# A change to a kernel

A Trainium2 kernel in Tile. Each change is traced through the code before it is run; then its result is given, and at the end why.

## The inputs

From the reference program:

~~~python
D_MODEL = 1024
BATCH = 1
SEQ = 512
DEPTH = 2
A_HEADS = 8
A_HEAD_DIM = 64
A_WIDTH = A_HEADS * A_HEAD_DIM
A_DECAY_LORA = 64
A_ICLR_LORA = 64
A_GATE_LORA = 128
A_GN_EPS = 64e-5
A_SIZES = (A_WIDTH, A_WIDTH, A_WIDTH, A_DECAY_LORA, A_ICLR_LORA, A_GATE_LORA)
A_COLS = sum(A_SIZES)
B_HEADS = 4
B_KEY_DIM = 64
B_VAL_DIM = 128
B_KEY_WIDTH = B_HEADS * B_KEY_DIM
B_VAL_WIDTH = B_HEADS * B_VAL_DIM
B_GATE_LORA = 16
B_GATE_TAU = 16.0
B_CHUNK = 64
B_NORM_EPS = 1e-5
B_SIZES = (B_KEY_WIDTH, B_KEY_WIDTH, B_VAL_WIDTH, B_VAL_WIDTH, B_GATE_LORA)
B_COLS = sum(B_SIZES)
EVEN_COLS = A_COLS + B_COLS
EVEN_OUT = A_WIDTH + B_VAL_WIDTH
C_HEADS = 8
C_HEAD_DIM = 128
C_WIDTH = C_HEADS * C_HEAD_DIM
C_IDX_HEADS = 4
C_IDX_DIM = 64
C_INDEX_TOPK = 256
C_QBLOCK = 128
C_SIZES = (C_WIDTH, C_HEAD_DIM, C_HEAD_DIM, C_IDX_HEADS * C_IDX_DIM, C_IDX_DIM, C_IDX_HEADS)
ODD_COLS = sum(C_SIZES)
ROPE_THETA = 10000.0
N_EXPERTS = 16
N_GROUPS = 4
TOP_K = 2
D_EXPERT = 256
LN_EPS = 1e-5
~~~

The reference program's inputs, by name, type and shape:

~~~text
x: float32 [1, 512, 1024]
w_in_even: float32 [1, 1024, 3344]
a_mu: float32 [1, 1792]
a_w0: float32 [1, 512]
a_w2: float32 [1, 64, 512]
a_a0: float32 [1, 512]
a_a2: float32 [1, 64, 512]
a_g2: float32 [1, 128, 512]
a_kk_scale: float32 [1, 512]
a_ka_scale: float32 [1, 512]
a_r_k: float32 [1, 8, 64]
a_gn_g: float32 [1, 512]
a_gn_b: float32 [1, 512]
b_gate_w2: float32 [1, 16, 256]
b_gate_b: float32 [1, 256]
b_norm_g: float32 [1, 512]
w_out_even: float32 [1, 1024, 1024]
w_in_odd: float32 [1, 1024, 1604]
c_ik_ln_g: float32 [1, 64]
c_ik_ln_b: float32 [1, 64]
w_out_odd: float32 [1, 1024, 1024]
ln1_g: float32 [2, 1024]
ln1_b: float32 [2, 1024]
ln2_g: float32 [2, 1024]
ln2_b: float32 [2, 1024]
router_w: float32 [1024, 16]
router_bias: float32 [16]
exp_w_gate: float32 [2, 16, 1024, 256]
exp_w_up: float32 [2, 16, 1024, 256]
exp_w_down: float32 [2, 16, 256, 1024]
~~~

## The kernel

This version passes the check below. Parts that the changes do not touch are left out, as marked.

~~~python
import math
from contextlib import ExitStack
import numpy as np
import concourse.bass as bass
import concourse.tile as tile
from concourse import mybir
from concourse._compat import with_exitstack
F32 = mybir.dt.float32
F32R = mybir.dt.float32r
I32 = mybir.dt.int32
BF16 = mybir.dt.bfloat16
AF = mybir.ActivationFunctionType
ALU = mybir.AluOpType
AX = mybir.AxisListType
PSUM = bass.MemoryType.PSUM
DRAM = bass.MemoryType.DRAM
P = 128
T = 512
# ... lines 19 to 29 stand in the diff
LN_EPS = 1e-5
PC_MU, PC_W0, PC_A0, PC_KK, PC_KA, PC_RK, PC_GNG, PC_GNB, PC_GB, PC_NG = 0, 14, 18, 22, 26, 30, 34, 38, 42, 44
NPRM = 48
# ... lines 33 to 38 left out
def split_hi_lo(nc, hi, lo, src):
    return (nc.scalar.copy(hi, src),
            nc.vector.tensor_tensor(lo, src, hi.bitcast(F32), op=ALU.subtract))
# ... lines 42 to 44 left out
    nc.tensor.matmul(out, al, bh, start=False, stop=stop)
def layer0_mixers(tc, k, I, dbg):
    nc = tc.nc
# ... lines 48 to 55 stand in the diff
        NV1, NV2, NSM, NSV, NCH = 13, 4, 3, 2, 1
        prm = cst.tile([P, NPRM], F32, name="prm")
        nc.sync.dma_start(prm, I["prm"])
# ... lines 59 to 62 left out
        xh = xp.tile([P, KC, T], F32R, name="xh", tag="xh")
        xl = xp.tile([P, KC, T], F32R, name="xl", tag="xl")
        first = k.w.get(I["w0"][0], cut=2)
        for c in range(KC):
            xr = vp.tile([P, T], F32, name="xr", tag="v", bufs=NV1)
            nc.sync.dma_start(xr, I["xT"][c * P:(c + 1) * P, :])
            split_hi_lo(nc, xh[:, c], xl[:, c], xr)
        def proj_cm(blk, ncol=P):
            wh, wl = (z[:, 0:KC * ncol].rearrange("p (k c) -> p k c", k=KC)
                      for z in (k.w.get(I["w0x"] if ncol < P else I["w0"][blk], KC * ncol) if blk else first))
            o = ps.tile([P, T], F32, name="pj", tag="pj", bufs=2)
            for c in range(KC):
                mm3(nc, o[:ncol], wh[:, c, :ncol], wl[:, c, :ncol], xh[:, c], xl[:, c], c == 0, c == KC - 1)
            return o
        def shifted(blk, dst):
            o = proj_cm(blk)
            tmp = pm.tile([P, T + 1], F32, name="shtmp", tag="shtmp")
            nc.gpsimd.memset(tmp[:, 0:1], 0.0)
            nc.scalar.activation(tmp[:, 1:T + 1], o, AF.Copy, scale=col(PC_MU, blk))
            nc.vector.scalar_tensor_tensor(dst, o, mcol(PC_MU, blk), tmp[:, 0:T], op0=ALU.mult, op1=ALU.add)
        xwa = pm.tile([P, T], F32, name="xwa", tag="xwa", bufs=1)
        shifted(0, xwa)
        xg = pm.tile([P, T], F32, name="xg", tag="xg", bufs=1)
        shifted(1, xg)
        if dbg:
            dbg("pm_xwa", xwa); dbg("pm_xg", xg)
# ... lines 89 to 96 left out
        rst = cload("c_rst", [P, T])
# ... lines 98 to 105 left out
        nc.scalar.activation(xg, xg, AF.Sigmoid)
        V = lambda name: vp.tile([P, T], F32, name=name, tag="v", bufs=NV1)
        V2 = lambda name: v2p.tile([P, T], F32, name=name, tag="v2", bufs=NV2)
        SM = lambda name, shape=(P, T): ps.tile(list(shape), F32, name=name, tag="sm", bufs=NSM)
        SV = lambda name, shape=(P, T): ps.tile(list(shape), F32, name=name, tag="sv", bufs=NSV)
        tt, stt, ts = nc.vector.tensor_tensor, nc.vector.scalar_tensor_tensor, nc.vector.tensor_scalar
# ... lines 112 to 118 left out
        def spread(small, n, V=V, SM=SM, eng=nc.gpsimd):
            w = V("sprd").rearrange("p (i e d) -> p i e d", i=NT, e=n)
            eng.tensor_copy(w, small.unsqueeze(3).to_broadcast([P, NT, n, P // n]))
            o = SM("sp")
            for i in range(NT):
# ... lines 124 to 129 stand in the diff
            nc.scalar.activation(sg, zp, AF.Sigmoid, bias=col(PC_W0, p))
            ap_ = SM("ap")
            mm(ap_, wa2[64:128, p * P:(p + 1) * P], xwa[64:128], start=True, stop=True)
# ... lines 133 to 148 left out
            pp = rp.tile([P, 8, 65], F32, name="pp", tag="pp")
# ... lines 150 to 156 left out
            ar = rp.tile([P, NT, 2, P], F32, name="ar", tag="ar")
# ... lines 158 to 184 left out
            AQ = rp.tile([P, 8, 256], F32, name="AQ", tag="AQ")
            R = rp.tile([P, NT, 2, P], F32, name="R", tag="R")
            TK = rp.tile([P, NT, 3, P], F32, name="TK", tag="TK")
# ... lines 188 to 242 left out
        def rwkv_solve(d):
            p, AQ, R, TK, xbd, ar, pp, yks, bon = (d[n] for n in ("p", "AQ", "R", "TK", "xbd", "ar", "pp", "yks", "bon"))
            U = sp.tile([P, NT, 2, P], F32, name="U", tag="U")
            for e in range(2):
# ... lines 247 to 259 left out
                z2 = SV("z2", (P, NT, P))
# ... lines 261 to 298 left out
            yp = SV("yp")
# ... lines 300 to 396 left out
        def gla_out():
# ... lines 398 to 404 left out
            for h in range(4):
# ... lines 406 to 413 left out
                if dbg:
                    dbg(f"yb{h}", k.y[:, 4 + h])
        st = [None] * 4
        for tok in L0_ORDER.split():
            if tok[0] == "p":
                st[int(tok[1])] = rwkv_pair(int(tok[1]))
            elif tok[0] == "s":
                rwkv_solve(st[int(tok[1])])
            elif tok[0] == "h":
                gla_heads(int(tok[1]))
            elif tok == "v":
                gla_v()
            elif tok == "c":
                k.constants(V)
            elif tok == "w":
                es2.close()
# ... lines 430 to 432 left out
def behind(tc, a, b, wait=False):
    c, r = mybir.DependencyClass, mybir.DependencyReason
    info = mybir.DependencyInfo(c.Sync, r.DATA) if wait else mybir.DependencyInfo(c.NoSync, r.DATA)
# ... lines 436 to 454 stand in the diff
            if self.flight and len(self.loads) >= self.flight:
                behind(self.tc, ld, self.loads[-self.flight], wait=True)
            self.loads.append(ld)
# ... lines 458 to 464 stand in the diff
    v = pool.tile(shape, F32, name=tag + "v", tag=tag + "v")
    nc.vector.tensor_scalar(v, src, scale, eps, op0=ALU.mult, op1=ALU.add)
# ... lines 467 to 479 left out
    for hf in range(2):
# ... lines 481 to 490 left out
def ln_root(nc, sm, mv, v, y, _=None):
# ... lines 492 to 496 left out
def out_proj_ln(tc, k, L, sm, hp, proj, g, b, order):
    nc = tc.nc
    gw, gs, bw = k.gw[L]
    stt = nc.vector.scalar_tensor_tensor
    B, R, HT, LG = {}, {}, {}, {}
# ... lines 502 to 506 left out
    def turn(i, hf):
        if hf == 0:
            HT[i] = hp.tile([P, KC, P], F32, name="hT", tag="hT")
        tp = k.ps.tile([P, 4, P], F32, name="htp", tag="sm", bufs=3)
        for c in range(4):
            cc = hf * 4 + c
            nc.tensor.transpose(tp[:, c], k.h[:, i, cc * P:(cc + 1) * P], k.ident)
        k.turned = nc.scalar.copy(HT[i][:, hf * 4:hf * 4 + 4], tp)
# ... lines 515 to 520 left out
        R[i] = ln_root(nc, sm, *m)
# ... lines 522 to 524 left out
        k.late = [nc.scalar.activation(t, k.eps, AF.Sigmoid)]
# ... lines 526 to 541 left out
    def rest():
# ... lines 543 to 555 left out
        def late():
# ... lines 557 to 559 left out
    before = None
    for i, hf in order:
# ... lines 562 to 587 left out
    for L in range(2):
# ... lines 589 to 597 left out
def route(nc, k, rp, sm, hp, lg, rest, dbg=None):
    tt, stt, ts = nc.vector.tensor_tensor, nc.vector.scalar_tensor_tensor, nc.vector.tensor_scalar
    R = lambda name, *sh, dt=F32: sm.tile([P] + list(sh), dt, name=name, bufs=1)
    K = lambda name, *sh, dt=F32: k.rp.tile([P] + list(sh), dt, name=name, tag=name)
# ... lines 602 to 607 left out
    pr = R("rpr", 16, 6)
# ... lines 609 to 611 left out
    gs = R("rgs", NT, 4)
    nc.vector.tensor_reduce(gs.rearrange("p i g -> p (i g)"), pr, axis=AX.X, op=ALU.max)
    gm, ing = R("rgm", NT, 1), R("ring", NT, 4)
    nc.vector.tensor_reduce(gm, gs, axis=AX.X, op=ALU.max)
    tt(ing, gs, gm.to_broadcast([P, NT, 4]), op=ALU.is_equal)
    tt(ing, ing, k.desc[:, None, 12:16].to_broadcast([P, NT, 4]), op=ALU.mult)
    nc.vector.tensor_reduce(gm, ing, axis=AX.X, op=ALU.max)
    tt(ing, ing, gm.to_broadcast([P, NT, 4]), op=ALU.not_equal)
    selm = R("rselm", NT, 16)
# ... lines 621 to 623 left out
    m8, r2, r1 = R("rm8", NT, 8), R("rr2", NT, 16), R("rr1", NT, 16)
# ... lines 625 to 629 left out
    M = R("rM", NT, 16, dt=BF16)
    ts(M, r2, BIG, None, op0=ALU.is_equal)
    cum = k.ps.tile([P, NT + 1, 16], F32, name="cum", tag="ch", bufs=1)
    for i in range(NT + 1):
        for j in range(min(i + 1, NT)):
            nc.tensor.matmul(cum[:, i], k.tri if j == i else k.ones, M[:, j], start=j == 0, stop=j == min(i, NT - 1))
# ... lines 636 to 639 left out
    OH = R("roh", 2, NT, 16)
    ts(OH[:, 0], r1, BIG, None, op0=ALU.is_equal)
    stt(OH[:, 1], r2, BIG, OH[:, 0], op0=ALU.is_equal, op1=ALU.subtract)
    L = K("rL", 2, NT, 3, 16, dt=F32R)
    tt(L[:, :, :, 0], OH, k.tok1.unsqueeze(3).to_broadcast([P, 2, NT, 16]), op=ALU.mult)
# ... lines 645 to 653 stand in the diff
            nc.tensor.matmul(lst[:, a:b].rearrange("p a e -> p (a e)"), E[:, n // NT, n % NT],
                             L[:, n // NT, n % NT, a:b].rearrange("p a e -> p (a e)"), start=n == 0, stop=n == 7)
    lists(0, 1)
    tgt = K("rtgt", 16, dt=I32)
    ts(tgt, lst[:, 0], 1024.0, None, op0=ALU.add)
    gv, den, gf = R("rgv", 2, NT, 1), R("rden", NT, 1), R("rgf", 2, NT, 16)
    tt(tmp, s[:, None].to_broadcast([P, 2, NT, 16]), OH, op=ALU.mult)
    nc.vector.tensor_reduce(gv, tmp, axis=AX.X, op=ALU.add)
    tt(den, gv[:, 0], gv[:, 1], op=ALU.add)
    ts(den, den, ALPHA, None, op0=ALU.mult)
# ... lines 664 to 666 left out
    nc.scalar.copy(L[:, :, :, 1], gf)
    tt(L[:, :, :, 2], gf, L[:, :, :, 1].bitcast(F32), op=ALU.subtract)
    lists(1, 3)
    dl = K("rdl", NT, 2)
    for i in range(NT):
        ts(dl[:, i], lst[:, 0, 14:16], 1024.0 - P * i, None, op0=ALU.add)
# ... lines 673 to 684 stand in the diff
def overflow_lists(nc, k, rp):
    tt, stt, ts = nc.vector.tensor_tensor, nc.vector.scalar_tensor_tensor, nc.vector.tensor_scalar
    rk, Lr, cnt = k.route[:3]
    R = lambda name, *sh, dt=F32: rp.tile([P] + list(sh), dt, name=name)
    LB = R("oLB", 2, 3, 16)
    fl = R("ofl", 3, 16)
    for b in range(3):
        lst = k.ps.tile([P, 3, 16], F32, name="olst", tag="sm", bufs=3)
        n_ = 0
        for q in range(2):
            for i in range(NT):
                d = rp.tile([P, 1], F32, name="od", tag="od", bufs=2)
                ts(d, rk[:, q, i], -128.0 * (b + 1), None, op0=ALU.add)
                e_ = rp.tile([P, P], F32R, name="re", tag="re", bufs=2)
                ts(e_, k.iota, d, None, op0=ALU.is_equal)
# ... lines 700 to 704 left out
        ts(fl[:, b], cnt, 128.0 * (b + 1), None, op0=ALU.is_gt)
    f48 = fl.rearrange("p b e -> p (b e)")
    zero, inc, oh = R("ozero", 48), R("oinc", 48), R("ooh", 48)
    nc.vector.memset(zero, 0.0)
    nc.vector.tensor_tensor_scan(inc, f48, zero, 0.0, op0=ALU.add, op1=ALU.add)
    ecol = R("oecol", 3, 16)
    ts(ecol, k.desc[:, None, :].to_broadcast([P, 3, 16]), -1.0, 16.0, op0=ALU.mult, op1=ALU.add)
    tmp = R("otmp", 48)
    V = R("oV", 3, 7)
    srcs = [LB[:, 0].rearrange("p b e -> p (b e)"), LB[:, 1].rearrange("p b e -> p (b e)"), ecol.rearrange("p b e -> p (b e)")]
    for n in range(7):
        stt(oh, inc, float(n + 1), f48, op0=ALU.is_equal, op1=ALU.mult)
        for j, v in enumerate(srcs):
            tt(tmp, v, oh, op=ALU.mult)
            nc.vector.tensor_reduce(V[:, j, n:n + 1], tmp, axis=AX.X, op=ALU.add)
    tgt, ex = R("otgt", 7, dt=I32), R("oex", 7, dt=I32)
    ts(tgt, V[:, 0], 1024.0, None, op0=ALU.add)
    nc.vector.tensor_copy(ex, V[:, 2])
    return tgt, V[:, 1], ex
def overflow_block(nc, k, I, L, xp, hp, yp, xg, tgt, gate, ex, n):
    tt, stt = nc.vector.tensor_tensor, nc.vector.scalar_tensor_tensor
    e = nc.sync.value_load(ex[0:1, n:n + 1], min_val=0, max_val=15)
    nc.gpsimd.indirect_dma_start(out=xg, out_offset=None, in_=k.hD,
                                 in_offset=bass.IndirectOffsetOnAxis(ap=tgt[:, n:n + 1], axis=0),
                                 bounds_check=T - 1, oob_is_err=False)
    xT = xp.tile([P, KC, P], F32, name="oxT", tag="xgh")
    for hf in range(2):
        tp = k.ps.tile([P, 4, P], F32, name="oxtp", tag="sm", bufs=3)
        for c in range(4):
            cc = hf * 4 + c
            nc.tensor.transpose(tp[:, c], xg[:, cc * P:(cc + 1) * P], k.ident)
        nc.scalar.copy(xT[:, hf * 4:hf * 4 + 4], tp)
    gu = k.ps.tile([P, 512], F32, name="ogu", tag="pj", bufs=2)
    for j in range(4):
        w = xp.tile([P, 1024], F32, name="ow", tag="xgl")
        nc.sync.dma_start(w, I["wgu"][L, bass.ds(e, 1), :, j * 1024:(j + 1) * 1024].rearrange("o p c -> (o p) c"))
        for c2 in range(2):
            c = 2 * j + c2
            nc.tensor.matmul(gu, xT[:, c], w[:, c2 * 512:c2 * 512 + 512], start=c == 0, stop=c == KC - 1)
    sg = hp.tile([P, 256], F32, name="osg", tag="sg")
    nc.scalar.activation(sg, gu[:, 0:256], AF.Sigmoid)
    tt(sg, gu[:, 0:256], sg, op=ALU.mult)
    hh = hp.tile([P, 256], F32, name="ohh", tag="ohh", bufs=1)
    stt(hh, sg, gate[:, n:n + 1], gu[:, 256:512], op0=ALU.mult, op1=ALU.mult)
    tp = k.ps.tile([P, 2, P], F32, name="ohtp", tag="sm", bufs=3)
    for f in range(2):
        nc.tensor.transpose(tp[:, f], hh[:, f * P:(f + 1) * P], k.ident)
    ht = hp.tile([P, 2, P], F32, name="oht", tag="hth")
    nc.scalar.copy(ht, tp)
    wd = []
    for f in range(2):
        w = xp.tile([P, 1024], F32, name="ow", tag="xgl")
        nc.sync.dma_start(w, I["wdn"][L, bass.ds(e, 1), f].rearrange("o p c -> (o p) c"))
        wd.append(w)
    ys = yp.tile([P, D], F32, name="oys", tag="ys")
    for hf in range(2):
        cs = slice(hf * 512, hf * 512 + 512)
        yo = k.ps.tile([P, 512], F32, name="oyo", tag="sv", bufs=2)
        for f in range(2):
            nc.tensor.matmul(yo, ht[:, f], wd[f][:, cs], start=f == 0, stop=f == 1)
        nc.scalar.copy(ys[:, cs], yo)
    nc.gpsimd.indirect_dma_start(out=k.Y, out_offset=bass.IndirectOffsetOnAxis(ap=tgt[:, n:n + 1], axis=0),
                                 in_=ys, in_offset=None, bounds_check=T - 1, oob_is_err=False, compute_op=ALU.add)
def moe_ln(tc, k, I, L, w, xgp, xgs, tail, dbg):
    nc = tc.nc
    tt, stt = nc.vector.tensor_tensor, nc.vector.scalar_tensor_tensor
    with ExitStack() as es:
        pool = lambda name, bufs=1, **kw: es.enter_context(tc.tile_pool(name=f"{name}{L}", bufs=bufs, reuse_waits="tile", **kw))
# ... lines 773 to 783 stand in the diff
                tp = k.ps.tile([P, 4, P], F32, name="xtp", tag="sm", bufs=3)
                for c in range(4):
                    cc = hf * 4 + c
# ... lines 787 to 799 stand in the diff
                    mm3(nc, gu, xh[:, c], xl[:, c], wh[:, cs], wl[:, cs], c == 0, c == KC - 1)
            sg = hp.tile([P, 256], F32, name="sg", tag="sg")
            nc.scalar.activation(sg, gu[:, 0:256], AF.Sigmoid)
            tt(sg, gu[:, 0:256], sg, op=ALU.mult)
            hh = hp.tile([P, 256], F32, name="hh", tag="hh")
            stt(hh, sg, gate[:, e:e + 1], gu[:, 256:512], op0=ALU.mult, op1=ALU.mult)
            H[e] = hh
        def hid_t(e):
            hh = H.pop(e)
# ... lines 809 to 811 left out
            hth = hp.tile([P, 2, P], F32R, name="hth", tag="hth")
            htl = hp.tile([P, 2, P], F32R, name="htl", tag="htl")
            split_hi_lo(nc, hth, htl, tp)
            H[e] = hth, htl
        def down(e):
# ... lines 817 to 823 stand in the diff
                cs = slice(hf * 512, hf * 512 + 512)
                yo = k.ps.tile([P, 512], F32, name="yo", tag="sv", bufs=2)
                for f in range(2):
                    mm3(nc, yo, hth[:, f], htl[:, f], wd[f][0][:, cs], wd[f][1][:, cs], f == 0, f == 1)
                if e >= 14:
                    split_hi_lo(nc, ys[0][:, cs], ys[1][:, cs], yo)
                else:
                    nc.scalar.copy(ys[:, cs], yo)
            if e >= 14:
                Y.append(ys)
                return
            nc.gpsimd.indirect_dma_start(out=k.Y, out_offset=bass.IndirectOffsetOnAxis(ap=tgt[:, e:e + 1], axis=0),
                                         in_=ys, in_offset=None, bounds_check=T - 1, oob_is_err=False, compute_op=ALU.add)
        Y = []
        def further():
            ov = nc.values_load(k.route[3][0:1, 0:1], min_val=0, max_val=1)
# ... lines 840 to 865 stand in the diff
        Z = [zp.tile([P, D], F32, name="z", tag="tl") for _ in range(NT)]
        for i in range(NT):
            ld = nc.sync.dma_start(Z[i], k.Y[i * P:(i + 1) * P, :])
        g, b = xgs[1], xgs[2]
        for v, n in ((g, "ln2g"), (b, "ln2b")):
            k.last_load = nc.sync.dma_start(v, I[n][L:L + 1, :].partition_broadcast(P))
            behind(tc, k.last_load, ld)
        S, X, ZP = {}, {}, {}
        def total(i):
            ZP[i] = [k.ps.tile([P, 512], F32, name="zt", tag=("pj", "sv")[i % 2], bufs=2) for _ in range(2)]
            for hf, zp_ in enumerate(ZP[i]):
                cs = slice(hf * 512, hf * 512 + 512)
                nc.tensor.matmul(zp_, k.ident, Z[i][:, cs], start=True, stop=False)
                for o, y in zip(onehot, Y):
# ... lines 880 to 891 left out
        def finish(i):
            X[i] = k.h[:, i] if L == 0 else Z[i]
            stt(X[i], Z[i], S[i][1], b, op0=ALU.mult, op1=ALU.add)
# ... lines 895 to 900 left out
        def gain(i):
            stt(Z[i], Z[i], -0.5, g, op0=ALU.mult, op1=ALU.mult)
            X[i] = k.h[:, i] if L == 0 else Z[i]
            nc.gpsimd.tensor_tensor(X[i], Z[i], b, op=ALU.add)
        for i in range(NT):
            total(i)
        step = {"s": stats, "c": centre, "r": root, "f": finish, "n": norm, "g": gain, "d": lambda i: done(i, X[i])}
        with tc.manual_schedule(engines={mybir.EngineType.DVE}):
            for tok in TAIL[L].split():
                step[tok[0]](int(tok[1]))
def bvec(nc, pool, src, name, n=D):
    t = pool.tile([P, n], F32, name=name)
    nc.sync.dma_start(t, src.partition_broadcast(P))
# ... lines 914 to 920 stand in the diff
        for hf in range(2):
            tp = k.ps.tile([P, 4, P], F32, name="x1tp", tag="sm", bufs=3)
# ... lines 923 to 929 stand in the diff
def dsa(tc, k, I, es, weights, xt, dbg):
    nc = tc.nc
    tt, stt, ts = nc.vector.tensor_tensor, nc.vector.scalar_tensor_tensor, nc.vector.tensor_scalar
    mm = nc.tensor.matmul
    ps = k.ps
    SM = lambda name, shape=(P, 512): ps.tile(list(shape), F32, name=name, tag="sm", bufs=3)
# ... lines 936 to 943 stand in the diff
    ikT = cst.tile([P, T], F32, name="ikT")
    iw = cst.tile([P, NT, 4], F32, name="iw")
    def chunks(name, grp, ncol, lo=None):
        n = 1024 // ncol
        n0 = len(w.loads)
        cw = [w.get(I[name][grp, :, j * n * ncol:min(KC, (j + 1) * n) * ncol], min(KC - j * n, n) * ncol, lo)
              for j in range((KC + n - 1) // n)]
# ... lines 951 to 957 stand in the diff
    ikg, ikb = bvec(nc, cst, I["ikg"], "ikg", 64), bvec(nc, cst, I["ikb"], "ikb", 64)
    def rope(dst, src, tab, nh, hd):
        h2 = hd // 2
        cosb = tab[:, 0:1].unsqueeze(1).to_broadcast([P, nh, 2, h2])
# ... lines 962 to 973 stand in the diff
        for c in range(KC):
            wh, wl = wch(c)
            mm3(nc, o[:, 0:ncol], xh[:, c], xl[:, c], wh, wl, c == 0, c == KC - 1)
        return o
    oik = cst.tile([P, NT, 68], F32, name="oik")
    def kvi(i, wch):
        tsl = slice(i * P, (i + 1) * P)
        o = proj(i, wch, 324)
        kr = wk.tile([P, 1, P], F32, name="kr", tag="kr")
        rope(kr, o[:, 0:128].unsqueeze(1), rq[:, i], 1, 128)
        nc.scalar.copy(vt[:, i], o[:, 128:256])
        nc.scalar.copy(oik[:, i], o[:, 256:324])
        tp = SM("tpk", (P, P))
        nc.tensor.transpose(tp, kr[:, 0], k.ident)
        nc.scalar.copy(kT[:, tsl], tp)
    def iq(i, wch):
        tsl = slice(i * P, (i + 1) * P)
        o = proj(i, wch, 256)
        iqr = wk.tile([P, 4, 64], F32, name="iqr", tag="iqr")
        rope(iqr, o[:, 0:256].rearrange("p (h d) -> p h d", h=4), ri[:, i], 4, 64)
        tp = SM("tpi", (P, 2, P))
        for q in range(2):
            nc.tensor.transpose(tp[:, q], iqr[:, 2 * q:2 * q + 2].rearrange("p h d -> p (h d)"), k.ident)
        nc.scalar.copy(iqT[:, :, tsl], tp)
    def ik():
        o = oik
        ts(iw, o[:, :, 64:68], 1.0 / 16.0, None, op0=ALU.mult)
# ... lines 1001 to 1008 left out
        z = wk.tile([P, NT, 64], F32, name="ikz", tag="iqr")
        tt(z, o[:, :, 0:64], bc(mv[:, :, 0:1]), op=ALU.subtract)
# ... lines 1011 to 1022 stand in the diff
            (nc.gpsimd if a_ else nc.vector).tensor_tensor(z2[:, :, a_].rearrange("p i (a d) -> p i a d", a=2), a, b, op=ALU.add)
        tp = SM("tpik", (P, NT, P))
        for i in range(NT):
            nc.tensor.transpose(tp[:, i], z2[:, i].rearrange("p a d -> p (a d)"), k.ident)
        nc.scalar.copy(ikT.rearrange("p (i t) -> p i t", i=NT), tp)
    qT, mb = {}, {}
    def q(i, hg, wch):
# ... lines 1030 to 1036 stand in the diff
            nc.tensor.transpose(tp[:, h], qr[:, h], k.ident)
        nc.scalar.copy(qT[i][:, hg * 4:hg * 4 + 4], tp)
    def select(i):
        N = (i + 1) * P
# ... lines 1041 to 1052 stand in the diff
            else:
                stt(acc[:, 0:N], rl[:, 0:N], iw[:, i, h:h + 1], acc[:, 0:N], op0=ALU.mult, op1=ALU.add)
        tt(acc[:, i * P:N], acc[:, i * P:N], cm, op=ALU.add)
        for r in range(16):
            m8 = sm.tile([P, 8], F32, name="m8", tag="m8")
            nc.vector.max(m8, acc[:, 0:N])
            nc.vector.match_replace(acc[:, 0:N], m8, acc[:, 0:N], -3e38)
# ... lines 1060 to 1066 stand in the diff
        ol = xt.tile([P, D], F32R, name="tl", tag="tl").rearrange("p (c t) -> p c t", c=KC)
        for hg in range(2):
            PT = [at.tile([P, 4, P], F32, name="PT", tag="PT", bufs=4) for _ in range(i + 1)]
            Lm = []
            for h in range(4):
                lm = at.tile([P, T], F32, name="Lm", tag="Lm", bufs=4)
# ... lines 1073 to 1077 left out
                ts(mx, mx, -sc, None, op0=ALU.mult)
# ... lines 1079 to 1081 left out
                Lm.append(lm)
            for j in range(i + 1):
                tp = SM("ptp", (P, 4, P))
                for h in range(4):
                    nc.tensor.transpose(tp[:, h], Lm[h][:, j * P:(j + 1) * P], k.ident)
                nc.scalar.copy(PT[j], tp)
            op_ = ps.tile([P, 4, P], F32, name="ao", tag="ch", bufs=1)
# ... lines 1089 to 1096 stand in the diff
        iq(i, wb)
# ... lines 1098 to 1105 stand in the diff
                q(i, hg, wq[hg])
        elif tok[0] == "s":
            select(i)
# ... lines 1109 to 1112 left out
    if dbg:
        for i in range(NT):
            dbg(f"att{i}", O[i][0].bitcast(F32))
    return w, hp, lambda c, i: (O[i][0][:, c], O[i][1][:, c])
@with_exitstack
def tile_trunk(ctx, tc, I, out, dbg=None):
    nc = tc.nc
    k = Ctx()
    k.I = I
    k.ps = ctx.enter_context(tc.tile_pool(name="ps", bufs=1, space=PSUM))
    cp = ctx.enter_context(tc.tile_pool(name="cp", bufs=1))
    dp = ctx.enter_context(tc.tile_pool(name="dp0", bufs=1, space=DRAM))
    k.ident = load_const(nc, cp, I, "c_ident", [P, P])
    hy = cp.tile([P, KC * T], F32, name="hy")
    k.rp = ctx.enter_context(tc.tile_pool(name="rp", bufs=1))
    k.y = hy.rearrange("p (c t) -> p c t", c=KC)
    k.h = hy.rearrange("p (i d) -> p i d", i=NT)
    trunk(tc, ctx, k, I, out, dp, dbg)
def trunk(tc, ctx, k, I, out, dp, dbg):
    nc = tc.nc
    with ExitStack() as es:
        def pool(name, bufs=1, to=es, **kw):
            return to.enter_context(tc.tile_pool(name=name, bufs=bufs, reuse_waits="tile", **kw))
        rc = rp = k.rp
        def constants(V):
# ... lines 1138 to 1141 left out
            k.iota = load_const(nc, k.rp, I, "c_iota", [P, P])
# ... lines 1143 to 1161 left out
        def gather_bufs(xgp):
            xgs = [xgp.tile([P, D], F32, name=f"xg{j}", tag=f"xg{j}") for j in range(3)]
            return xgs
        def load_wo(L, w, js, lo=None):
# ... lines 1166 to 1173 left out
        def mixer_out(L, proj, to, hp, order, vec):
            sm = pool(f"sm{L}", 2, to)
            g, b = vec
            for v, n in ((g, "ln1g"), (b, "ln1b")):
                nc.sync.dma_start(v, I[n][L:L + 1, :].partition_broadcast(P))
            with tc.manual_schedule(engines={mybir.EngineType.DVE, mybir.EngineType.Pool}):
                rest = out_proj_ln(tc, k, L, sm, hp, proj, g, b, order)
                route(nc, k, rp, sm, hp, k.lg, rest, dbg)
            if dbg:
                dbg(f"h{L}", k.h); dbg(f"lg{L}", k.lg)
        with ExitStack() as ex:
            with ExitStack() as e1:
                e2 = e1.enter_context(ExitStack())
                k.xp, k.pm = (e2.enter_context(tc.tile_pool(name=n, bufs=b)) for n, b in (("l0x", 1), ("l0pm", 2)))
                o = Ctx()
                def out_first():
                    few = pool("wraw", FEW, e1, side="right")
                    spl = pool("wspl0", NSPL, e1, side="right")
                    o.w = w = Weights(tc, [(few, FEW)], spl, FLIGHT)
                    o.few = few
                    o.yh = k.xp.tile([P, KC, T], F32R, name="yh", tag="xh")
                    o.yl = k.xp.tile([P, KC, T], F32R, name="yl", tag="xl")
                    o.yt = lambda c, i: tuple(z[:, c, i * P:(i + 1) * P] for z in (o.yh, o.yl))
                    for c in YORDER[:-1]:
                        split_hi_lo(nc, o.yh[:, c], o.yl[:, c], k.y[:, c])
                    o.wo = load_wo(0, w, (2, 3, 0, 1))
                    for i in PART:
                        nc.vector.scalar_tensor_tensor(half(i, 0), resid(i, 0), ALPHA, products(o.wo, o.yt, i, 0, YORDER[:-1]),
                                                       op0=ALU.mult, op1=ALU.add)
                def resid(i, hf):
                    x = k.pm.tile([P, T + 1], F32, name="xr", tag="shtmp")[:, 0:T]
                    nc.sync.dma_start(x, I["x"][i * P:(i + 1) * P, hf * 512:hf * 512 + 512])
                    return x
                def proj(i, hf):
                    if hf or i not in PART:
                        nc.vector.scalar_tensor_tensor(half(i, hf), resid(i, hf), ALPHA, products(o.wo, o.yt, i, hf, YORDER),
                                                       op0=ALU.mult, op1=ALU.add)
                    else:
                        nc.vector.tensor_tensor(half(i, hf), half(i, hf), products(o.wo, o.yt, i, hf, YORDER[-1:]), op=ALU.add)
                k.out_first = out_first
# ... lines 1214 to 1248 stand in the diff
    out = np.zeros((len(blocks), P, KC, P), w.dtype)
    for b, idx in enumerate(blocks):
        out[b] = w[:, idx].reshape(KC, P, P).transpose(1, 0, 2)
    return out.reshape(len(blocks), P, KC * P)
def host_layout(inp):
    A = {n: np.asarray(v) for n, v in inp.items()}
    I = {}
    x = A["x"][0]
    I["x"] = x
    I["xT"] = np.ascontiguousarray(x.T)
    r = lambda a, n: list(range(a, a + n))
# ... lines 1260 to 1263 left out
    mu_blocks = list(blocks)
# ... lines 1265 to 1274 left out
    for base, n, cnt in ((PC_W0, "a_w0", 4), (PC_A0, "a_a0", 4), (PC_KK, "a_kk_scale", 4), (PC_KA, "a_ka_scale", 4),
                         (PC_RK, "a_r_k", 4), (PC_GNG, "a_gn_g", 4), (PC_GNB, "a_gn_b", 4), (PC_GB, "b_gate_b", 2),
                         (PC_NG, "b_norm_g", 4)):
        prm[:, base:base + cnt] = A[n][0].reshape(cnt, P).T
# ... lines 1279 to 1286 left out
    I["wgu"] = np.ascontiguousarray(wg).reshape(2, 16, P, KC * 512)
# ... lines 1288 to 1292 left out
        I[n] = np.ascontiguousarray(z).reshape(g, P, KC * len(cols) // g)
# ... lines 1294 to 1316 left out
    same = (s // 64) == (t // 64)
# ... lines 1318 to 1336 left out
    arrays, I = {}, {}
# ... lines 1338 to 1340 left out
        I[name] = nc.dram_tensor(f"in_{name}_dram", a.shape, mybir.dt.from_np(a.dtype), kind="ExternalInput").ap()
# ... lines 1342 to 1346 left out
~~~

## The check

Each version is built for the chip and then run in the instruction-level simulator with its race detector on. The run must end, and the outputs must be finite and agree with the reference within bounds. A version can fail by a data race, a semaphore race, a deadlock, NaN or inf, wrong values, a read of memory that it has not written, or a refusal by the build. The simulator fills memory that was never written with NaN and refuses most reads of bytes that still belong to an earlier tile. Tile gives a tile its slot at its first write; tiles of one tag take their slots in the order in which the code first writes them, while other ready work may be reordered; a deadlock over slots is found when the kernel is built. The race detector takes semaphore waits and drains, with what follows from them, as order. Queue order serves between TensorE's matmuls and transposes, except in the row-tile case below; on another engine it does not order a compute instruction's write after an earlier compute instruction's read, whatever the distance. It also counts as data races, when nothing orders them, two engines on one PSUM bank and 32-partition quadrant, reads included; two matmuls from different row tiles of one tiling mode into one bank and quadrant; and two Pool instructions in which different Q7 cores both read or both write the same 16 partitions, the cores being counted from each operand's start partition. A wait on an engine's compute instruction covers its earlier compute instructions. Most reads of SBUF or PSUM bytes last written under another tensor's name are refused, padding included.

## Change 1, to the kernel above

~~~diff
--- before.py
+++ after.py
@@ -19,11 +19,17 @@
 D = 1024
 NT = T // P
 KC = D // P
-FEW = 3
+FEW = 8
 L0_ORDER = "p0 p1 c s0 v p2 h0 s1 p3 h1 s2 o s3 w"
 YORDER = [4, 5, 6, 7, 0, 1, 2, 3]
 PART = (2, 3, 0, 1)
-NRAW, NSPL, FLIGHT = (14, 4, 11, 10), 6, 3
+NRAW, NSPL, FLIGHT = (11, 4, 11, 2, 3), 5, 3
+HSLOT = ((2, 3, 0, 1), (0, 3, 2, 1))
+FUR = -1
+NPRE, LO0 = (0, 2), (0, 1, 2, 3)
+DORDER, ORD1 = "q0 s3 a0 q3 s2 q2 a3 s1 q1 a2 a1", (0, 3, 2, 1)
+ROPE, LO1 = 512, "pvvp"
+XB, PAD = 0, 2
 TAIL = ["s0 c0 r0 f0 s1 n1 d0 s2 n2 g1 s3 g2 d1 c3 r3 f3 d2 d3", "s0 c0 r0 f0 d0 s1 n1 s2 n2 g1 s3 g2 c3 r3 f3 d1 d2 d3"]
 CDEC = math.exp(-0.5)
 ALPHA = 4.0 ** 0.25
@@ -48,8 +54,10 @@
     with ExitStack() as es:
         pool = lambda name, bufs=1, to=es, **kw: to.enter_context(tc.tile_pool(name=name, bufs=bufs, **kw))
         xp, pm, cst, sml = k.xp, k.pm, pool("l0c"), pool("l0sm")
-        v2p, sp, rp, dr = pool("l0v2"), pool("l0s"), pool("l0r", 2), pool("l0d", 2, space=DRAM)
+        v2p, sp, dr = pool("l0v2"), pool("l0s"), pool("l0d", 2, space=DRAM)
+        rp1 = pool("l0r1")
         es2 = es.enter_context(ExitStack())
+        rps = pool("l0r0", 1, es2), rp1
         k.w = Weights(tc, [(pool("l0wr", 2, es2), 2)], pool("l0ws", 2, es2))
         vp, ln, kq = pool("l0v", 1, es2), pool("l0ln", 1, es2), pool("l0kq", 2, es2)
         ps = k.ps
@@ -124,6 +132,7 @@
                 nc.tensor.transpose(o[:, i * P:(i + 1) * P], w[:, i].rearrange("p e d -> p (e d)"), ident)
             return o
         def rwkv_pair(p):
+            rp = rps[p % 2]
             zp = SM("zp")
             mm(zp, wa2[0:64, p * P:(p + 1) * P], xwa[0:64], start=True, stop=True)
             sg = V("sg")
@@ -436,19 +445,23 @@
     tc.add_manual_dep(a.ins, b.ins.name, info, reason="order of transfers")
 class Weights:
     def __init__(self, tc, raws, split, flight=None):
-        self.tc, self.nc, self.split, self.flight = tc, tc.nc, split, flight
+        self.tc, self.nc, self.flight = tc, tc.nc, flight
+        self.splits = split if isinstance(split, list) else [split]
         self.loads = []
         self.rings(raws)
     def rings(self, raws):
-        self.turn, self.n = [p for p, n in raws for _ in range(n)], 0
+        self.turn, self.n = [r for raw in raws for r in ([raw[0]] * raw[1] if isinstance(raw, tuple) else [raw])], 0
+    def pair(self):
+        self.splits.append(self.splits.pop(0))
+        return [self.splits[-1].tile([P, 1024], F32R, name=n, tag=n) for n in ("wh", "wl")]
     def slot(self):
         self.n += 1
-        return self.turn[(self.n - 1) % len(self.turn)]
+        s = self.turn[(self.n - 1) % len(self.turn)]
+        return s if isinstance(s, bass.AP) else s.tile([P, 1024], F32, name="wr", tag="wr")
     def get(self, src, n=1024, lo=None, cut=1, late=()):
         nc = self.nc
-        r = self.slot().tile([P, 1024], F32, name="wr", tag="wr")
-        h = self.split.tile([P, 1024], F32R, name="wh", tag="wh")
-        l = self.split.tile([P, 1024], F32R, name="wl", tag="wl")
+        r = self.slot()
+        h, l = self.pair()
         for j in range(cut):
             s = slice(j * n // cut, (j + 1) * n // cut)
             ld = nc.sync.dma_start(r[:, s], src[:, s])
@@ -458,7 +471,7 @@
             with ExitStack() as es:
                 for ins in late:
                     es.enter_context(self.tc.issue_after(ins.ins))
-                nc.scalar.copy(h[:, s], r[:, s])
+                self.hi = nc.scalar.copy(h[:, s], r[:, s])
                 (lo or nc.vector).tensor_tensor(l[:, s], r[:, s], h[:, s].bitcast(F32), op=ALU.subtract)
         return h, l
 def rsqrt_col(nc, pool, src, scale, eps, shape, tag):
@@ -645,9 +658,15 @@
     tmp, rk = R("rtmp", 2, NT, 16), K("rk", 2, NT, 1)
     tt(tmp, cum[:, None, 0:NT].to_broadcast([P, 2, NT, 16]), OH, op=ALU.mult)
     nc.vector.tensor_reduce(rk, tmp, axis=AX.X, op=ALU.add)
-    E = hp.tile([P, 2, NT, P], F32R, name="rE", tag="hT")
+    E = k.E or hp.tile([P, 2, NT, P], F32R, name="rE", tag="hT")
     for q in range(2):
         tt(E[:, q], k.iota[:, None, :].to_broadcast([P, NT, P]), rk[:, q].to_broadcast([P, NT, P]), op=ALU.is_equal)
+    cnt = K("rcnt", 16)
+    nc.vector.tensor_copy(cnt, cum[:, NT])
+    mxc = R("rmxc", 1)
+    nc.vector.tensor_reduce(mxc, cnt, axis=AX.X, op=ALU.max)
+    ovf = K("rovf", 1, dt=I32)
+    k.late.append(ts(ovf, mxc, 128.0, None, op0=ALU.is_gt))
     lst = k.ps.tile([P, 3, 16], F32, name="lst", tag="sm", bufs=3)
     def lists(a, b):
         for n in range(8):
@@ -673,12 +692,6 @@
     gate = K("rgate", 16)
     nc.scalar.copy(gate, lst[:, 1])
     tt(gate, gate, lst[:, 2], op=ALU.add)
-    cnt = K("rcnt", 16)
-    nc.vector.tensor_copy(cnt, cum[:, NT])
-    mxc = R("rmxc", 1)
-    nc.vector.tensor_reduce(mxc, cnt, axis=AX.X, op=ALU.max)
-    ovf = K("rovf", 1, dt=I32)
-    k.late.append(ts(ovf, mxc, 128.0, None, op0=ALU.is_gt))
     k.route = (rk, L, cnt, ovf, tgt, gate, dl)
     if dbg:
         dbg("r_gate", gate)
@@ -773,11 +786,13 @@
         yp, rp, hp, xp = pool("my", 2), pool("mr"), pool("mh", 2), pool("mx", 2)
         tgt, gate, dl = k.route[4:]
         X, H = {}, {}
-        def gather(e):
+        def fetch(e):
             xg = xgs[e % 3]
             nc.gpsimd.indirect_dma_start(out=xg, out_offset=None, in_=k.hD,
                                          in_offset=bass.IndirectOffsetOnAxis(ap=tgt[:, e:e + 1], axis=0),
                                          bounds_check=T - 1, oob_is_err=False)
+        def turn(e):
+            xg = xgs[e % 3]
             xh = xp.tile([P, KC, P], F32R, name="xgh", tag="xgh")
             xl = xp.tile([P, KC, P], F32R, name="xgl", tag="xgl")
             for hf in range(2):
@@ -787,13 +802,15 @@
                     nc.tensor.transpose(tp[:, c], xg[:, cc * P:(cc + 1) * P], k.ident)
                 split_hi_lo(nc, xh[:, hf * 4:hf * 4 + 4], xl[:, hf * 4:hf * 4 + 4], tp)
             X[e] = xh, xl
-        def gate_up(e, mid=None):
+        W = {}
+        def chunk(e, j):
+            return w.get(I["wgu"][L, e, :, j * 1024:(j + 1) * 1024], lo=nc.gpsimd if (j in LO0 if e == 0 else j == (1 if e > 13 else 3)) else None,
+                         late=k.late if e < 2 and (e or j > 1) else ())
+        def gate_up(e):
             xh, xl = X.pop(e)
             gu = k.ps.tile([P, 512], F32, name="gu", tag="pj", bufs=2)
             for j in range(4):
-                if j == 2 and mid:
-                    mid()
-                wh, wl = w.get(I["wgu"][L, e, :, j * 1024:(j + 1) * 1024], lo=nc.gpsimd if j == 3 or e == 0 else None, late=k.late if e < 2 and (e or j > 1) else ())
+                wh, wl = W.pop((e, j), None) or chunk(e, j)
                 for c2 in range(2):
                     c = 2 * j + c2
                     cs = slice(c2 * 512, c2 * 512 + 512)
@@ -817,7 +834,7 @@
             hth, htl = H.pop(e)
             wd = [w.get(I["wdn"][L, e, f], late=k.late if e < 2 else ()) for f in range(2)]
             if e >= 14:
-                ys = tuple(w.split.tile([P, D], F32R, name=n, tag=n) for n in ("wh", "wl"))
+                ys = w.pair()
             else:
                 ys = yp.tile([P, D], F32, name="ys", tag="ys")
             for hf in range(2):
@@ -840,26 +857,30 @@
             with tc.If(ov > 0):
                 tgt2, gate2, ex = overflow_lists(nc, k, rp)
                 for n in range(7):
-                    overflow_block(nc, k, I, L, xp, hp, yp, xgs[0], tgt2, gate2, ex, n)
-        gather(0)
-        gather(1)
-        onehot = [xgp.tile([P, NT, P], F32R, name=f"onehot{j}") for j in range(2)]
+                    overflow_block(nc, k, I, L, xp, hp, yp, xgs[2 if FUR < 0 else 0], tgt2, gate2, ex, n)
+        for j in range(NPRE[L]):
+            W[0, j] = chunk(0, j)
+        fetch(0)
+        fetch(1)
+        if FUR < 0:
+            further()
+        turn(0)
+        turn(1)
+        E = k.E or xgp.tile([P, 2, NT, P], F32R, name="onehot")
+        onehot = [E[:, j] for j in range(2)]
         for j, o in enumerate(onehot):
             tt(o, k.iota[:, None, :].to_broadcast([P, NT, P]), dl[:, :, j:j + 1].to_broadcast([P, NT, P]), op=ALU.is_equal)
         gate_up(0)
         for e in range(16):
-            if e == 15:
+            if e == FUR:
                 further()
             hid_t(e)
             if e + 2 < 16:
-                gather(e + 2)
-            if e + 1 < 15:
+                fetch(e + 2)
+                turn(e + 2)
+            if e + 1 < 16:
                 gate_up(e + 1)
-                down(e)
-            elif e == 14:
-                gate_up(15, lambda: down(14))
-            else:
-                down(15)
+            down(e)
     zp, done = tail()
     with ExitStack() as es:
         sm = es.enter_context(tc.tile_pool(name=f"msm{L}", bufs=2, reuse_waits="tile"))
@@ -914,7 +935,7 @@
     return t
 def x1_split(nc, k, open_pool):
     xt = k.x1p = open_pool()
-    k.x1 = []
+    k.x1, k.split = [], {}
     def done(i, x):
         h = xt.tile([P, D], F32R, name="th", tag="th").rearrange("p (c t) -> p c t", c=KC)
         l = xt.tile([P, D], F32R, name="tl", tag="tl").rearrange("p (c t) -> p c t", c=KC)
@@ -923,7 +944,7 @@
             for c in range(4):
                 cc = hf * 4 + c
                 nc.tensor.transpose(tp[:, c], x[:, cc * P:(cc + 1) * P], k.ident)
-            last = split_hi_lo(nc, h[:, hf * 4:hf * 4 + 4], l[:, hf * 4:hf * 4 + 4], tp)
+            k.split[i, hf] = last = split_hi_lo(nc, h[:, hf * 4:hf * 4 + 4], l[:, hf * 4:hf * 4 + 4], tp)
         k.x1.append((h, l))
         k.after = last
     return xt, done
@@ -936,8 +957,14 @@
     SV = lambda name, shape=(P, 512): ps.tile(list(shape), F32, name=name, tag="sv", bufs=2)
     pool = lambda name, bufs=1, **kw: es.enter_context(tc.tile_pool(name=name, bufs=bufs, side="right", reuse_waits="tile", **kw))
     at, sm, wk, cst = pool("da", 2), pool("ds", 2), pool("dw", 2), pool("dc")
+    pool("pad").tile([P, PAD * 256], F32, name="pad")
     w = weights()
     hp = pool("dh")
+    turns = [0] * 4
+    def part(j):
+        turns[j] += 1
+        return k.room[j][:, turns[j] % 2 * 512:turns[j] % 2 * 512 + 512]
+    LOS = [nc.gpsimd if c == "p" else None for c in LO1]
     kT = cst.tile([P, T], F32, name="kT")
     vt = cst.tile([P, NT, P], F32, name="vt")
     iqT = hp.tile([P, 2, T], F32, name="iqT", tag="hT")
@@ -951,7 +978,8 @@
         behind(tc, w.loads[n0], k.last_load)
         k.last_load = w.loads[-1]
         return lambda c: tuple(z[:, (c % n) * ncol:(c % n + 1) * ncol] for z in cw[c // n])
-    wa = chunks("w1a", 0, 324)
+    wa = chunks("w1a", 0, 324, LOS[0])
+    if XB: behind(tc, k.split[XB, 0][0], w.hi)
     rq = load_const(nc, cst, I, "c_ropeq", [P, NT, 2, 64])
     ri = load_const(nc, cst, I, "c_ropei", [P, NT, 2, 32])
     cm = load_const(nc, cst, I, "c_caus", [P, P])
@@ -962,12 +990,12 @@
         sinb = tab[:, 1:2].to_broadcast([P, nh, h2])
         s4 = src.rearrange("p h (a d) -> p h a d", a=2)
         v = lambda z: z[:, 0:nh * hd].rearrange("p (h a d) -> p h a d", h=nh, a=2)
-        a = v(wk.tile([P, 512], F32, name="rpa", tag="rpa"))
+        a = v(part(0))
         tt(a, s4, cosb, op=ALU.mult)
-        b = v(wk.tile([P, 512], F32, name="rpb", tag="rpb", bufs=1))
+        b = v(k.room[3][:, 0:512])
         stt(b[:, :, 0], s4[:, :, 1], -1.0, sinb, op0=ALU.mult, op1=ALU.mult)
         tt(b[:, :, 1], s4[:, :, 0], sinb, op=ALU.mult)
-        nc.gpsimd.tensor_tensor(dst.rearrange("p h (a d) -> p h a d", a=2), a, b, op=ALU.add)
+        (nc.gpsimd if nh * hd > ROPE else nc.vector).tensor_tensor(dst.rearrange("p h (a d) -> p h a d", a=2), a, b, op=ALU.add)
     def proj(i, wch, ncol):
         o = ps.tile([P, 512], F32, name="pq", tag="pj", bufs=2)
         xh, xl = k.x1[i]
@@ -1011,12 +1039,12 @@
         tt(z, z, bc(rs), op=ALU.mult)
         tt(z, z, ikg[:, None, :].to_broadcast([P, NT, 64]), op=ALU.mult)
         tt(z, z, ikb[:, None, :].to_broadcast([P, NT, 64]), op=ALU.add)
-        z2 = wk.tile([P, NT, 2, 64], F32, name="ikz2", tag="qr")
+        z2 = part(1).rearrange("p (i a d) -> p i a d", i=NT, a=2)
         v = lambda y: y[:, 0:NT * 64].rearrange("p (i a d) -> p i a d", i=NT, a=2)
-        a = v(wk.tile([P, 512], F32, name="rpa", tag="rpa"))
+        a = v(part(0))
         z4 = z.rearrange("p i (a d) -> p i a d", a=2)
         tt(a, z4, ri[:, :, 0:1].to_broadcast([P, NT, 2, 32]), op=ALU.mult)
-        b = v(wk.tile([P, 512], F32, name="rpb", tag="rpb", bufs=1))
+        b = v(k.room[3][:, 0:512])
         stt(b[:, :, 0], z4[:, :, 1], -1.0, ri[:, :, 1], op0=ALU.mult, op1=ALU.mult)
         tt(b[:, :, 1], z4[:, :, 0], ri[:, :, 1], op=ALU.mult)
         for a_ in range(2):
@@ -1030,7 +1058,7 @@
         if hg == 0:
             qT[i] = at.tile([P, 8, P], F32, name="qT", tag="qT")
         o = proj(i, wch, 512)
-        qr = wk.tile([P, 4, P], F32, name="qr", tag="qr")
+        qr = part(1).rearrange("p (h d) -> p h d", h=4)
         rope(qr, o.rearrange("p (h d) -> p h d", h=4), rq[:, i], 4, 128)
         tp = SM("tpq", (P, 4, P))
         for h in range(4):
@@ -1041,12 +1069,12 @@
         if i == 0:
             mb[0] = cm
             return
-        acc = wk.tile([P, T], F32, name="acc", tag="acc", bufs=1)
+        acc = k.room[3][:, 512:1024]
         for h in range(4):
             hs = slice(64 * (h % 2), 64 * (h % 2) + 64)
             sp = SV("isc")
             mm(sp[:, 0:N], iqT[hs, h // 2, i * P:(i + 1) * P], ikT[hs, 0:N], start=True, stop=True)
-            rl = wk.tile([P, T], F32, name="rl", tag="rl")
+            rl = part(2)
             nc.scalar.activation(rl[:, 0:N], sp[:, 0:N], AF.Relu)
             if h == 0:
                 ts(acc[:, 0:N], rl[:, 0:N], iw[:, i, h:h + 1], None, op0=ALU.mult)
@@ -1060,7 +1088,7 @@
         mb[i] = at.tile([P, T], F32, name="mb", tag="mb")
         ts(mb[i][:, 0:N], acc[:, 0:N], -3e38, -1e30, op0=ALU.not_equal, op1=ALU.mult)
     sc = 128.0 ** -0.5
-    O = []
+    O = {}
     def attend(i):
         N = (i + 1) * P
         oh = xt.tile([P, D], F32R, name="th", tag="th").rearrange("p (c t) -> p c t", c=KC)
@@ -1089,8 +1117,8 @@
             for j in range(i + 1):
                 mm(op_.rearrange("p h t -> p (h t)"), vt[:, j], PT[j].rearrange("p h t -> p (h t)"), start=j == 0, stop=j == i)
             split_hi_lo(nc, oh[:, hg * 4:hg * 4 + 4], ol[:, hg * 4:hg * 4 + 4], op_)
-        O.append((oh, ol))
-    wb = chunks("w1b", 0, 256, nc.gpsimd)
+        O[i] = oh, ol
+    wb = chunks("w1b", 0, 256, LOS[1])
     for i in range(NT):
         kvi(i, wa)
     for i in range(NT):
@@ -1098,8 +1126,8 @@
         if i == 0:
             ik()
     with tc.issue_after(k.after[0].ins), tc.issue_after(k.after[1].ins):
-        wq = [chunks("w1q", 0, 512), chunks("w1q", 1, 512, nc.gpsimd)]
-    for tok in "q0 s1 q1 a0 s2 q2 a1 s3 q3 a2 a3".split():
+        wq = [chunks("w1q", 0, 512, LOS[2]), chunks("w1q", 1, 512, LOS[3])]
+    for tok in DORDER.split():
         i = int(tok[1])
         if tok[0] == "q":
             for hg in range(2):
@@ -1214,35 +1242,43 @@
                 layer0_mixers(tc, k, I, dbg)
                 w, few, c = o.w, o.few, YORDER[-1]
                 split_hi_lo(nc, o.yh[:, c], o.yl[:, c], k.y[:, c])
-                raws = [(pool("wraw0", NRAW[0], e1, side="right"), NRAW[0]), (few, FEW)]
+                raws = [(few, FEW), (pool("wraw0", NRAW[0], e1, side="right"), NRAW[0])]
                 w.rings(raws)
                 xgp = pool("xg0_", 1, e1, side="right")
                 xgs = gather_bufs(xgp)
+                k.E = xgp.tile([P, 2, NT, P], F32R, name="rE")
                 nc.gpsimd.memset(xgs[0], 0.0)
                 mixer_out(0, proj, e2, pool("hTp", 1, e2), [(i, hf) for i in (2, 3, 0, 1) for hf in range(2)], xgs[1:])
                 e2.close()
-                w.rings(raws + [(pool("wraw0b", NRAW[1], e1, side="right"), NRAW[1])])
-                moe_ln(tc, k, I, 0, w, xgp, xgs,
-                       lambda: x1_split(nc, k, lambda: pool("x1t", NT, ex)), dbg)
+                elow = e1.enter_context(ExitStack())
+                low = pool("wrawb", NRAW[1], elow)
+                w.rings(raws + [(low, NRAW[1])] + [k.h[:, i] for i in HSLOT[0]])
+                moe_ln(tc, k, I, 0, w, xgp, xgs, lambda: elow.close() or x1_split(nc, k, lambda: pool("x1t", NT, ex)), dbg)
             if dbg:
                 dbg("x1", k.h)
+            few = pool("wraw1", 3, side="right")
+            room = pool("room", side="right")
+            k.room = [room.tile([P, D], F32, name=f"room{j}") for j in range(4)]
             with ExitStack() as e1:
-                w, hp, yt = dsa(tc, k, I, e1, lambda: Weights(tc, [(pool("wraw1", 3, e1, side="right"), 3)], pool("wspl1", 8, e1, side="right")),
-                                k.x1p, dbg)
+                w, hp, yt = dsa(tc, k, I, e1, lambda: Weights(tc, [(few, 3)], [p for n in (5, 3) for p in [pool(f"wspl{n}", n, e1, side="right")] * n]), k.x1p, dbg)
                 lnp = pool("lnp1", 1, e1)
+                k.E = None
                 wo = load_wo(1, w, range(NT), nc.gpsimd)
                 def proj(i, hf):
                     nc.vector.scalar_tensor_tensor(half(i, hf), half(i, hf), ALPHA, products(wo, yt, i, hf, range(KC)),
                                                    op0=ALU.mult, op1=ALU.add)
-                mixer_out(1, proj, e1, hp, [(i, hf) for i in range(NT) for hf in range(2)],
+                mixer_out(1, proj, e1, hp, [(i, hf) for i in ORD1 for hf in range(2)],
                           [lnp.tile([P, D], F32, name=n) for n in ("ln1g", "ln1b")])
         with ExitStack() as e1:
+            right = lambda name, n: (pool(name, n, e1, side="right"), n)
+            raws = [(few, 3)] + k.room + [right("wraw2", NRAW[2])]
             xgp = pool("xg1_", 1, e1, side="right")
             xgs = gather_bufs(xgp)
             for xg in xgs:
                 nc.gpsimd.memset(xg, 0.0)
-            w = Weights(tc, [(pool(f"wraw2{n}", NRAW[n], e1, side="right"), NRAW[n]) for n in (2, 3)],
-                        pool("wspl2", NSPL, e1, side="right"), FLIGHT)
+            spl = right("wspl2", NSPL)[0]
+            raws += [k.h[:, i] for i in HSLOT[1]] + [right("wraw3", NRAW[3]), right("wraw4", NRAW[4])]
+            w = Weights(tc, raws, spl, FLIGHT)
             moe_ln(tc, k, I, 1, w, xgp, xgs, lambda: (
                 pool("zt", NT, e1), lambda i, x: nc.sync.dma_start(out[i * P:(i + 1) * P, :], x)), dbg)
 def _blocks(w, blocks):
~~~

### Trace

1. The hunks in order.
- Constants: `FEW` 3→8, `NRAW` (11,4,11,2,3), `NSPL` 5; new `HSLOT`, `FUR=-1`, `NPRE`, `DORDER`, `ORD1`, `ROPE=512`, `XB=0`, `PAD=2`.
- Layer 0: `l0r` (2 slots) becomes two pools of one slot, `rps[p % 2]`; `l0r0` is in `es2`.
- `Weights`: rings accept plain APs, `pair()` rotates over split pools.
- `route`: `E = k.E or ...`; the `cnt`/`ovf` block moves up.
- `moe_ln`: `gather` splits into `fetch` and `turn`; `further()` moves before the experts and uses `xgs[2]`; `NPRE` chunks preload; `onehot` reuses `k.E`.
- `x1_split`: records `k.split`.
- `dsa`: unwritten tile `pad`; scratch tiles become halves of `k.room[j]`; new `DORDER`; `O` becomes a dict.
- `trunk`: rings include `k.h[:, i]` and `k.room`; pools `wraw1`, `room`, `wrawb` get new lifetimes.

2. Layer-0 pools. Does `l0r0` close before its last reader? The order is "p0 p1 c s0 v p2 h0 s1 p3 h1 s2 o s3 w". p0 and p2 use `l0r0`, p1 and p3 use `rp1`. p2's first write needs s0 finished, and s0 is traced before it; p3 likewise follows s1. s2 is traced before `w`, which runs `es2.close()`. Both slot chains are acyclic. `rp1` opens before `es2`, so stack order is kept.

3. `route`. `cnt` reads `cum[:, NT]`, which the matmul loop above has written. The move is harmless. `k.E or ...` with `k.E` a tile takes the truth value of an AP; the Trainium skill does not say how that behaves. The `W.pop(...) or chunk` form tests a non-empty tuple. Layer 0's `onehot` overwrites `k.E` after the `lists` matmuls read it, on one tile that Tile tracks. In layer 1 `k.E = None` is set before `mixer_out(1)` and stays so, giving a fresh "onehot".

4. `further()` first. Is `xgs[2]` fully written? The gather has `oob_is_err=False`, so rows with skipped indices keep their old content.
- Layer 0: only `xgs[0]` is memset, but `mixer_out(0, ..., xgs[1:])` loads `ln1g` and `ln1b` across all partitions of `xgs[1]` and `xgs[2]`. The content is finite.
- Layer 1: all three are memset.
- `xgs[2]` is not needed until `fetch(2)`, so the gathers for experts 0 and 1 survive the `If` block.
- The overflow block takes tags "xgh", "xgl", "pj", "ys" while no expert tile holds them, since `turn(0)` comes later.
- In layer 1 two pairs of `wspl2` are held across the `If` for `W[0,0]`, `W[0,1]`; the block uses no `w` pair, so no cycle arises.
- The seeding of `k.Y` lies in lines left out.

5. Pair slots with `NSPL` = 5. Each pair is released after its matmuls. At the end, pairs count as follows: e=14 runs `gate_up(15)` (four pairs, each freed in turn), then `down(14)`: wd0, wd1, ys14, three live. e=15: ys14 stays, plus wd0, wd1, ys15, four live of five. `load_wo(0, ...)` holds pairs of `wspl0`; its body is left out, and with `(2, 3, 0, 1)` a count of four or eight chunks cannot be settled from the print. In layer 1 eight pairs exist as before. For layer 0, `products(o.wo, yt, i, 0, ...)` in `out_first` uses half 0 only, which suggests loading by halves; this stays unverified.

6. `k.h` as weight staging. Is the residual still needed? Layer 0's ring is 8 + 11 + 4 pool slots + 4 APs = 27 entries for 96 loads; loads 24 to 27, 51 to 54, 78 to 81 land in `k.h[:, 2,3,0,1]`. Experts gather from `k.hD`, not `k.h`. `total(i)` starts from `k.Y` through `k.ident` and adds the onehot products; `den` is scaled by `ALPHA`, which fits a residual seeded into `k.Y`. The printed tail only writes `k.h`: `X[i] = k.h[:, i] if L == 0`. Lines 880 to 891 are left out. All accesses go to the tensor `hy`, so the loads wait on the earlier reads by `turn` and the stores, and the tail's write waits on the split's reads. In layer 1, 3 + 4 + 11 + 4 + 2 + 3 = 27, and `k.h` is last read in `out_proj_ln`.

7. Rooms in `dsa`. Do the two halves alias live values?
- `part(0)`: `a` is written, then consumed by the add in the same `rope` call. Halves alternate 512, 0, 512.
- `b` is `room[3][:, 0:512]` and `acc` is `room[3][:, 512:1024]`: disjoint columns.
- `part(1)`: `z2` needs 4·2·64 = 512 columns, `qr` needs 4·128 = 512. Each is transposed before the next but one `part(1)`.
- `part(2)`: `rl[:, 0:N]` is written by ScalarE, read by VectorE at once.
- Every read range is written first under the room's name. `nh*hd` is 128, 256 or 512, never above `ROPE`, so the add is on VectorE with SBUF operands starting at partition 0.
The dependencies are those of ordinary tile slices.

8. `DORDER` "q0 s3 a0 q3 s2 q2 a3 s1 q1 a2 a1". `mb[0]` is set only by `select(0)`, and neither the old nor the new order holds s0; the passing order attended tile 0, so left-out lines cover it.
- `qT`, two slots: q0; q3; q2 needs q0 free (a0 is earlier); q1 needs q3 free (a3 is earlier).
- `mb`, two slots: s3, s2; s1 needs mb3 free, after a3, which is traced earlier.
- "th"/"tl", four slots, all held by `x1[0..3]`: O0 needs x1[0], freed after q0. O3 needs any slot: x1[3] frees after q3. O2 and O1 follow q2 and q1. Should slots rotate strictly, O3 would need x1[1], freed by q1, which needs qT3, freed by a3. The transposed `oh` write for hg=0 precedes a3's hg=1 use of qT3, which would cycle through the single "ch" bank only after the scores: hg=1's scores need Lm slots, already released by hg=0's transposes, so qT3 can free without `oh`. The scheduler also allocates from a free pool. Neither reading closes a cycle.

9. Pool order. `wraw1` and `room` open on the right in `es`, after the layer-0 `e1` has closed its right pools; `dsa` pools stack above and close first. On the left, `elow.close()` precedes the opening of `x1t`. `wrawb` tiles are fully consumed by then in trace order.

10. Space, per partition. Layer-0 MoE: raw 23×4 = 92 KiB (before 21×4 = 84), split 40 (before 48), `rE` 4 replacing `onehot` 4: unchanged. During the mixers `few` grows 20 KiB and `spl` shrinks 8, against 4 for the earlier `rE`; the total cannot be formed. `dsa`: rooms 16 + pad 2 replace rpa 4, rpb 2, qr 4, acc 2, rl 4 = 16, a growth of at most 2 KiB. Layer-1 MoE: 12 + 16 + 64 + 40 = 132, before 84 + 48 = 132.

11. The unwritten `pad` tile gets no slot write and is never read; whether the builder objects is not stated in the Trainium skill. `XB = 0` skips the manual edge.

12. Weighing. No fault is certain from the printed lines. The riskiest new access is the weight load into `k.h[:, i]`; it is closed by gathers reading `in_=k.hD` and by the tail writing `X[i] = k.h[:, i]`, on one tracked tensor. Remaining risks, in order met: a refusal for space around `out_first`, a slot deadlock with five pairs, a stale read from reused pool space. The version should pass.

Verdict before the run: it passes the check (chance of passing: 66 in 100).

### Result

The version passed the check.

## Why change 1 passed

A near version deadlocked:

~~~text
DeadlockException: Deadlock detected!
Tile oxT_4045 (needed by I-3836, BassTileConditionalBlock from kernel.py::855) is waiting for a slot of tag 'xgh' of pool 'mx0' (bufs=2); only 1 of that tag's slots is held (by xgh_3750), but this control-flow block can't start until as many are free as its body uses.
Tile wh_4596 (needed by I-4599, InstTensorCopy from kernel.py::474) is waiting for a slot of tag 'wh' (without tag= or offset=, a tile's tag is its name) of pool 'wspl0' (bufs=5); all of that tag's slots are held by wh_4537, wh_4549, wh_4561, wh_4573, wh_4590.
[cut]
~~~

From that version to this one (the hunks that bear on the fault; 3 others are left out):

~~~diff
--- before.py
+++ after.py
@@ -26,5 +26,5 @@
 NRAW, NSPL, FLIGHT = (11, 4, 11, 2, 3), 5, 3
 HSLOT = ((2, 3, 0, 1), (0, 3, 2, 1))
-FUR = 0
+FUR = -1
 NPRE, LO0 = (0, 2), (0, 1, 2, 3)
 DORDER, ORD1 = "q0 s3 a0 q3 s2 q2 a3 s1 q1 a2 a1", (0, 3, 2, 1)
@@ -787,9 +787,11 @@
         tgt, gate, dl = k.route[4:]
         X, H = {}, {}
-        def gather(e):
+        def fetch(e):
             xg = xgs[e % 3]
             nc.gpsimd.indirect_dma_start(out=xg, out_offset=None, in_=k.hD,
                                          in_offset=bass.IndirectOffsetOnAxis(ap=tgt[:, e:e + 1], axis=0),
                                          bounds_check=T - 1, oob_is_err=False)
+        def turn(e):
+            xg = xgs[e % 3]
             xh = xp.tile([P, KC, P], F32R, name="xgh", tag="xgh")
             xl = xp.tile([P, KC, P], F32R, name="xgl", tag="xgl")
@@ -856,13 +858,13 @@
                 tgt2, gate2, ex = overflow_lists(nc, k, rp)
                 for n in range(7):
-                    overflow_block(nc, k, I, L, xp, hp, yp, xgs[0], tgt2, gate2, ex, n)
+                    overflow_block(nc, k, I, L, xp, hp, yp, xgs[2 if FUR < 0 else 0], tgt2, gate2, ex, n)
         for j in range(NPRE[L]):
             W[0, j] = chunk(0, j)
-        if FUR == -2:
+        fetch(0)
+        fetch(1)
+        if FUR < 0:
             further()
-        gather(0)
-        gather(1)
-        if FUR == -1:
-            further()
+        turn(0)
+        turn(1)
         E = k.E or xgp.tile([P, 2, NT, P], F32R, name="onehot")
         onehot = [E[:, j] for j in range(2)]
~~~

The tightest place was the `tc.If(ov > 0)` block in `further()`. Its body calls `overflow_block` seven times, and each call takes `xT = xp.tile(..., name="oxT", tag="xgh")` from the pool `mx`, which has two slots and also holds the experts' `xh` tiles. The rule is in the near version's message: the block "can't start until as many are free as its body uses", so one held slot of 'xgh' already stops it.

In the near version `FUR = 0` placed `further()` inside the expert loop at e = 0, after `gather(0)`, `gather(1)` and `gate_up(0)`. One "xgh" slot was then held by xgh_3750, likely expert 1's `xh`, which only `gate_up(1)` releases, and that is traced after the block. The five held 'wh' slots of 'wspl0' are likely a consequence, their matmuls standing behind the stuck block.

Here `FUR = -1` and the split of `gather` give the order `fetch(0)`, `fetch(1)`, `further()`, `turn(0)`, `turn(1)`. The experts' tiles of the tags "xgh" and "xgl" are first written in `turn`, so both slots are free when the block starts. `xgs[2 if FUR < 0 else 0]` keeps the block's gather off the rows already fetched into `xgs[0]`. In the earlier passing kernel the block ran at `e == 15`, after `gate_up(15, ...)` had freed every "xgh" tile.

The trace in hindsight. Step 4 decided it: the block takes "xgh" and "xgl" before `turn(0)`, and `xgs[2]` is free until `fetch(2)`. Step 10 is false in "4 for the earlier `rE`": in `route` it was a tile of tag "hT" in `hTp`, taking no space of its own, so moving it into `k.E` frees nothing while `hTp` is open. Its 132 for layer 1 counts `wraw1` and `room` (12 + 16 KiB), which stay open from `dsa` onward, so that total stands. Steps 4, 5, 6 and 8 rested on left-out lines (`k.Y` seeding, `load_wo`, the tail, `select(0)`). The pass settles space, five pairs, `pad`, `k.E or` and `DORDER` for the build and simulator; the chip is not run.

To carry over. When a `tc.If` block moves within a pipelined loop, list the pool tags its body allocates and check that, at the new position, the tiles of those tags held by work traced after the block still leave as many slots free as its body uses; as the message puts it, the block can't start until then.
